# A change to a kernel

A Trainium2 kernel in raw Bass for eight cores. Each change is traced through the code before it is run; then its result is given, and at the end why.

## The inputs

From the reference program:

~~~python
D_MODEL = 1024
BATCH = 8
SEQ = 2048
DEPTH = 2
N_MIXERS = 2
N_RET_LAYERS = (DEPTH + 1) // 2
N_DSA_LAYERS = DEPTH // 2
RET_HEADS = 4
RET_DK = D_MODEL // RET_HEADS
RET_DV = 2 * RET_DK
RET_CHUNK = 128
RET_IN = 2 * RET_HEADS * RET_DK + 2 * RET_HEADS * RET_DV
ATT_HEADS = 8
ATT_DH = D_MODEL // ATT_HEADS
ATT_KV_HEADS = 2
IDX_HEADS = 8
IDX_DH = 64
TOPK_MAX = 256
Q_BLOCK = 64
DSA_IN = (ATT_HEADS * ATT_DH + 2 * ATT_KV_HEADS * ATT_DH
          + IDX_HEADS * IDX_DH + IDX_DH + IDX_HEADS)
D_FF = 4 * D_MODEL
ROPE_THETA = 10000.0
EPS = 1e-6
def setup_inputs(seed: int = 0) -> dict:
    key = jax.random.key(seed)
    ks = jax.random.split(key, 16)
    nrm = lambda k, shape, scale: jax.random.normal(k, shape, jnp.float32) * scale
    gain = lambda k, shape: 1.0 + 0.02 * jax.random.normal(k, shape, jnp.float32)
    x = jax.random.normal(ks[0], (BATCH, SEQ, D_MODEL), jnp.float32)
    positions = jnp.broadcast_to(jnp.arange(SEQ, dtype=jnp.int32), (BATCH, SEQ))
    return {
        "x": x,
        "positions": positions,
        "attn_norm": gain(ks[1], (DEPTH, D_MODEL)),
        "ret_w_in": nrm(ks[2], (N_RET_LAYERS, D_MODEL, RET_IN), D_MODEL ** -0.5),
        "ret_out_norm": gain(ks[3], (N_RET_LAYERS, RET_HEADS, RET_DV)),
        "ret_w_out": nrm(ks[4], (N_RET_LAYERS, RET_HEADS * RET_DV, D_MODEL), (RET_HEADS * RET_DV) ** -0.5),
        "dsa_w_in": nrm(ks[5], (N_DSA_LAYERS, D_MODEL, DSA_IN), D_MODEL ** -0.5),
        "dsa_q_norm": gain(ks[6], (N_DSA_LAYERS, ATT_DH)),
        "dsa_k_norm": gain(ks[7], (N_DSA_LAYERS, ATT_DH)),
        "dsa_kidx_norm": gain(ks[8], (N_DSA_LAYERS, IDX_DH)),
        "dsa_w_out": nrm(ks[9], (N_DSA_LAYERS, ATT_HEADS * ATT_DH, D_MODEL), (ATT_HEADS * ATT_DH) ** -0.5),
        "mlp_norm": gain(ks[10], (DEPTH, D_MODEL)),
        "mlp_w_up": nrm(ks[11], (DEPTH, D_MODEL, D_FF), D_MODEL ** -0.5),
        "mlp_w_down": nrm(ks[12], (DEPTH, D_FF, D_MODEL), D_FF ** -0.5),
    }
~~~

## The kernel

This version passes the check below. Parts that the changes do not touch are left out, as marked.

~~~python
import math
import numpy as np
import concourse.bass as bass
import concourse.mybir as mybir
from concourse.bass_utils import run_bass_kernel_spmd
F32 = mybir.dt.float32
BF16 = mybir.dt.bfloat16
I32 = mybir.dt.int32
ALU = mybir.AluOpType
AF = mybir.ActivationFunctionType
AX = mybir.AxisListType
NCORES = 8
S = 2048
D = 1024
NT = S // 128
KT = D // 128
DFF = 4096
EPS = 1e-6
RH, RDK, RDV = 4, 256, 512
RET_IN = 6144
AH, ADH, AG = 8, 128, 2
IH, IDH = 8, 64
DSA_IN = 2120
TOPK = 256
NBIS = 16
NEG = -30000.0
TWO_PI = 2 * math.pi
FG = 1024
NJ = FG // 128
NG = DFF // FG
NQK = (AH + AG) * ADH
WSC = IH ** -0.5 * IDH ** -0.5
HT = NT // 2
HS = S // 2
RUNS = [(0, 0), (0, 1), (1, 0), (1, 1)]
CH = {0: (0, 512, 4, 128, True), 1: (512, 1024, 4, 128, True), 2: (1024, 1536, 2, 128, True),
      3: (1536, 2048, 8, 64, False), 4: (2048, DSA_IN, 1, 64, True)}
CH_ORDER = [3, 4, 2, 0, 1]
WIN_AT = {3: 0, 2: 1, 0: 0, 1: 1, 4: 2}
HEADS = ["D", "AD", "AP", "AD", "AP", "AD", "DP", "AD"]
WO = 8
NWO = WO + NBIS + 1
CBC = NWO + NBIS + 1
KB = 1024
BASE = 16512
def cost(u):
    kind = u[0]
    if kind == "ix":
        return 0.7 * min(4, u[1] + 1 - 4 * u[2]) / 4
    if kind == "bi":
        return 1.0 + 0.13 * (u[1] + 1)
    return {"up": 1.7, "dn": 1.7, "oT": 1.5, "oM": 3.4, "nT": 0.5, "dt": 1.2, "dP": 1.8, "dR": 0.8, "dT": 0.4,
            "v": 1.7, "g": 1.7, "s": 0.3, "st": 0.6, "o": 1.0, "qk": 1.7, "kt": 0.9, "bp": 4.0, "bf": 3.0, "L": 0.6, "P": 0.6, "ev": 1.5, "op": 2.2}.get(kind, 0.0)
def merge(*streams, lead=1.0):
    streams = [s for s in streams if s]
    total = [sum(cost(u) for u in s) or 1.0 for s in streams]
    total[-1] *= lead
    at, done = [0] * len(streams), [0.0] * len(streams)
    out = []
    while True:
        best = None
        for i, s in enumerate(streams):
            if at[i] < len(s) and (best is None or done[i] * total[best] < done[best] * total[i]):
                best = i
        if best is None:
            return out
        u = streams[best][at[best]]
        out.append(u)
        done[best] += cost(u)
        at[best] += 1
def work_retention():
    def qk(h, tb):
        u = []
        for w in range(2):
            u += [("qk", h, w, tb, 0), ("qk", h, w, tb, 1), ("rope", h, w, tb)]
        return u
    def chunks(h):
        def pre(c):
            return [("v", h, c), ("g", h, c), ("s", h, c), ("st", h, c)]
        u = pre(0)
        for c in range(NT):
            if c + 1 < NT:
                u += pre(c + 1)
            u.append(("o", h, c))
        return u
    def tables(tb):
        return [("rt", tb, f, i) for f in "sc" for i in range(1, 8)]
    out, ready = [("rload",), ("lq", 0), ("lv", 0)], []
    for t in range(NT + 2):
        if t < NT:
            out.append(("n", 0, t))
            out += tables(t // 4)[t % 4 * 4:t % 4 * 4 + 4]
        if t >= 2:
            out.append(("nT", 0, t - 2))
            if (t - 2) % 4 == 3:
                ready += qk(0, (t - 2) // 4) + [("kt", 0, (t - 2) // 4)]
        out += ready[:2]
        ready = ready[2:]
    out += [("lq", 1)] + ready
    for h in range(RH):
        loads = ([("lv", h + 1)] if h + 1 < RH else []) + ([("lq", h + 2)] if h + 2 < RH else [])
        beside = []
        if h + 1 < RH:
            for tb in range(4):
                beside += qk(h + 1, tb) + ([("kt", h + 1, tb - 1)] if tb else [])
            beside.append(("kt", h + 1, 3))
        out += loads + merge(chunks(h), beside)
    return out
def with_norm(units, i, fed):
    out, wait = [], []
    for u in units:
        out.append(u)
        if u in fed:
            out.append(("n", i, fed[u]))
            wait.append(fed[u])
            if len(wait) > 2:
                out.append(("nT", i, wait.pop(0)))
    return out + [("nT", i, t) for t in wait]
def work_ret_out(half):
    tiles = list(range(half * HT, half * HT + HT))
    u = [("oT", tiles[0])]
    for t in tiles:
        if t + 1 in tiles:
            u.append(("oT", t + 1))
        u += [("oM", t, 0), ("oM", t, 1)]
    return with_norm(u, 1, {("oM", t, 1): t for t in tiles})
def work_mlp(l, half):
    run = RUNS.index((l, half))
    out = []
    for g in range(NG):
        G = run * NG + g
        for j in range(NJ):
            for tb in range(2):
                out.append(("up", G, j, tb))
                if g == 0 and run:
                    if j < HT // 2:
                        out.append(("xl", run, 2 * j + tb))
                if (j, tb) == (0, 1) and G:
                    out.append(("lm", G, 3))
                if (j, tb) == (4, 1) and G + 1 < 4 * NG:
                    out.append(("lm", G + 1, 0))
        down = []
        for part in range(2):
            for t in range(HT):
                down.append(("dn", G, part, t))
                if (part, t) == (0, 0) and G + 1 < 4 * NG:
                    down.append(("lm", G + 1, 1))
                if (part, t) == (1, 0) and G + 1 < 4 * NG:
                    down.append(("lm", G + 1, 2))
        if l == 0 and g == NG - 1:
            down = [("lg", 2, half)] + with_norm(down, 2, {("dn", G, 1, t): half * HT + t for t in range(HT)})
        out += down
    return out
def work_tables():
    return [("dtl",)] + [("dt", f, i) for f in ("sa", "ca", "si", "ci") for i in range(8)] + [("dts",)]
def work_project(half):
    tiles = range(half * HT, half * HT + HT)
    units = [(half, c, t) for c in CH_ORDER for t in tiles]
    out = [("tl", half)]
    for i in range(len(units) + 3):
        if i < len(units):
            h, c, t = units[i]
            out.append(("dP",) + units[i])
            if t == half * HT and c in (4, 0):
                out.append(("wl", half, 0 if c == 4 else 1))
        if 1 <= i < len(units) + 1:
            out.append(("dR",) + units[i - 1])
        if i >= 3:
            out.append(("dT",) + units[i - 3])
    return out + [("ld", half)]
def work_attend(half):
    tiles = list(range(half * HT, half * HT + HT))
    def index(qt):
        return [u for kb in range(qt // 4 + 1) for u in [("ix", qt, kb, hi) for hi in range(IH)] + [("ixf", qt, kb)]]
    def select(qt):
        return [("bp", qt)] + ([("bi", qt, k) for k in range(NBIS)] if qt >= 2 else []) + [("bf", qt)]
    def attend(qt):
        pairs = [(g, kt) for g in range(AG) for kt in range(qt + 1)]
        u = []
        for i in range(len(pairs) + 2):
            if i < len(pairs):
                u.append(("L", qt) + pairs[i])
            if i >= 2:
                g, kt = pairs[i - 2]
                u.append(("P", qt, g, kt))
                if kt == qt:
                    u.append(("ev", qt, g))
        return u
    out = []
    for e in tiles[0::2]:
        prepare = index(e) + index(e + 1)
        first, second = select(e), select(e + 1)
        for i in range(max(len(first), len(second)) - 1):
            prepare += first[i:i + 1] * (i < len(first) - 1) + second[i:i + 1] * (i < len(second) - 1)
        before = attend(e - 2) + attend(e - 1) if e - 2 in tiles else []
        out += merge(prepare, before) + [first[-1], second[-1]]
    out += [("xb", tiles[0]), ("xb", tiles[1])] + attend(tiles[-2]) + attend(tiles[-1])
    last = [("lg", 3, half), ("xb", tiles[2])]
    for qt in tiles:
        last += [("xb", qt + 3)] if qt + 3 in tiles else []
        last += [("op", qt, 0), ("op", qt, 1)]
    return out + with_norm(last, 3, {("op", t, 1): t for t in tiles})
PHASES = [
    work_retention(),
    [("lro",)] + [("lm", 0, i) for i in range(4)] + work_ret_out(0),
    merge(work_mlp(0, 0), work_ret_out(1) + work_tables() + [("wl", 0, c) for c in (3, 4, 2)]),
    merge(work_mlp(0, 1), work_project(0) + work_attend(0) + [("wl", 1, c) for c in (3, 4, 2)], lead=1.1),
    merge(work_mlp(1, 0), work_project(1) + work_attend(1)),
    work_mlp(1, 1),
]
ORDER = [u for phase in PHASES for u in phase]
RING_OF = {"v": "chunk", "g": "chunk", "s": "chunk", "st": "chunk", "o": "chunk", "qk": "qk", "oM": "out", "up": "mlp",
           "dn": "mlp", "dP": "dsa", "ix": "dsa", "L": "dsa", "op": "dsa", "pv": "pv", "on": "on", "nT": "tp",
           "kt": "tp", "oT": "tp", "dT": "tp", "bf": "tp"}
RINGS = [
# ... lines 216 to 222 left out
def fillings(u):
    kind = u[0]
    if kind == "st":
        return [u + (i,) for i in range(2)] if u[2] < NT - 1 else []
    if kind == "oT":
        return [u + (0,), u + (1,)]
    if kind == "bf":
        return [u + (k8,) for k8 in range(0, u[1] + 1, 8)]
    if kind == "P":
        return [("pv", u[1], u[2]), ("on", u[1], u[2])] if u[3] == 0 else []
    return [u] if kind in RING_OF else []
def bank_plan():
    bank, before, last = {}, {}, {}
# ... lines 236 to 246 left out
BANK, BEFORE = bank_plan()
def keys(*kinds):
    return [u for u in ORDER if u[0] in kinds]
class Mark:
    def __init__(self, nc, label, names, step=1):
        self.sem = nc.alloc_semaphore(label)
        self.step = step
        self.names = list(names)
        self.value = {name: (i + 1) * step for i, name in enumerate(self.names)}
    def at(self, *name):
        return self.sem, self.value[name[0] if len(name) == 1 else name]
    def up(self):
        return self.sem, self.step
def bc3(ap2d, n):
    return ap2d.unsqueeze(1).to_broadcast([ap2d.shape[0], n, ap2d.shape[1]])
def bc_last(ap2d, m):
    return ap2d.unsqueeze(2).to_broadcast([ap2d.shape[0], ap2d.shape[1], m])
ALL_INPUTS = [("x", [S, D], F32), ("positions", [S], I32), ("attn_norm", [2, D], F32),
# ... lines 265 to 269 left out
def build():
    nc = bass.Bass("TRN2", target_bir_lowering=False)
    dram = {name: nc.dram_tensor(name, shape, dty, kind="ExternalInput").ap() for name, shape, dty in ALL_INPUTS}
    K = {name: nc.dram_tensor(name, list(arr.shape), BF16 if arr.dtype != np.float32 else F32,
                              kind="ExternalInput").ap() for name, arr in consts().items()}
    out = nc.dram_tensor("out", [S, D], F32, kind="ExternalOutput").ap()
    xs0 = nc.dram_tensor("xs0", [S, D], F32, kind="Internal").ap()
    xs1 = nc.dram_tensor("xs1", [S, D], F32, kind="Internal").ap()
    xs2 = nc.dram_tensor("xs2", [S, D], F32, kind="Internal").ap()
    og = nc.dram_tensor("og", [S, RH * RDV], BF16, kind="Internal").ap()
    tabs = {f: nc.dram_tensor("tab_" + f, [128, NT * w], F32, kind="Internal").ap()
            for f, w in (("sa", 64), ("ca", 64), ("si", 32), ("ci", 32))}
    ret_w_in, ret_w_out = dram["ret_w_in"][0], dram["ret_w_out"][0]
    dsa_w_in, dsa_w_out = dram["dsa_w_in"][0], dram["dsa_w_out"][0]
    def rows(ap, t):
        return ap[t * 128:(t + 1) * 128, :]
    def sb(name, at, shape, dtype):
        return nc.alloc_sbuf_tensor_at(name, [128] + shape, dtype, offset=BASE + int(at * KB))
# ... lines 288 to 298 left out
    wall = sb("wall", 2.625, [NT, IH], F32)
    gq = sb("gq", 3.125, [ADH], F32)
    gk = sb("gk", 3.625, [ADH], F32)
    gki = sb("gki", 4.125, [IDH], F32)
    cos = sb("cos", 4.5, [S], F32)
    sin = sb("sin", 12.5, [S], F32)
    kdv = sb("kdv", 20.5, [RH], F32)
    epsq = sb("epsq", 20.75, [RH], F32)
    gain_o = sb("gain_o", 24.5, [RH, RDV], F32)
    maskT = sb("maskT", 32.5, [128], BF16)
    inv = sb("inv", 32.75, [1], F32)
    hT0 = sb("hT0", 33.5, [KT, S], BF16)
    wq = [sb("wq%d" % i, 65.5 + 4 * i, [KT, RDK], BF16) for i in range(2)]
    wk = [sb("wk%d" % i, 73.5 + 4 * i, [KT, RDK], BF16) for i in range(2)]
    wv = [sb("wv%d" % i, 81.5 + 8 * i, [KT, RDV], BF16) for i in range(2)]
    wg = [sb("wg%d" % i, 97.5 + 8 * i, [KT, RDV], BF16) for i in range(2)]
    qT2 = [sb("qT2%d" % i, 113.5 + 8 * i, [2, S], BF16) for i in range(2)]
    kT2 = [sb("kT2%d" % i, 129.5 + 8 * i, [2, S], BF16) for i in range(2)]
    ktm = [sb("ktm%d" % i, 145.5 + 8 * i, [NT, RDK], BF16) for i in range(2)]
    Tst = sb("Tst", 161.5, [2, RDV], F32)
    Sbf = [sb("Sbf%d" % i, 165.5 + 2 * i, [2, RDV], BF16) for i in range(2)]
    tm = [[sb("tm%d%d" % (i, j), 169.5 + 8 * i + 2 * j, [512], F32) for j in range(4)] for i in range(2)]
    vb = [sb("vb%d" % i, 185.5 + i, [RDV], BF16) for i in range(3)]
    sg = [sb("sg%d" % i, 188.5 + 2 * i, [RDV], F32) for i in range(3)]
    sgg = [sb("sgg%d" % i, 194.5 + 2 * i, [RDV], F32) for i in range(3)]
    sTm = [sb("sTm%d" % i, 200.5 + 0.25 * i, [128], BF16) for i in range(3)]
    ogs = [sb("ogs%d" % i, 201.5 + i, [RDV], BF16) for i in range(2)]
    ojunk = sb("ojunk", 203.5, [RDV], BF16)
    posi = sb("posi", 121.5, [S], I32)
    posf = sb("posf", 137.5, [S], F32)
    ra0 = sb("ra0", 153.5, [512], F32)
    rki = sb("rki", 155.5, [512], I32)
    rkf = sb("rkf", 157.5, [512], F32)
    xb0 = [sb("xb0%d" % i, (69.5, 77.5, 89.5)[i], [D], F32) for i in range(3)]
    xacc = sb("xacc", 4.5, [HT, D], F32)
    uT = sb("uT", 36.5, [NJ, HS], BF16)
    wup = [sb("wup%d" % i, 52.5 + 8 * i, [KT, FG // 2], BF16) for i in range(2)]
    wdn = [sb("wdn%d" % i, 68.5 + 8 * i, [NJ, 512], BF16) for i in range(2)]
    rl = [sb("rl%d" % i, 84.5 + 2 * i, [512], F32) for i in range(2)]
    hTh = [[sb("hT%d%d" % (i, half), 88.5 + 16 * half, [KT, HS], BF16) for half in range(2)] for i in range(1, 4)]
    gain = [sb("gain%d" % i, (93.5, 176.5, 180.5, 190.5)[i], [D], F32) for i in range(4)]
    hb = [[sb("hb%d%d" % (i, j), (105.5, 190.5, 184.5, 194.5)[i] + 2 * j, [D], BF16) for j in range((3, 3, 3, 2)[i])]
          for i in range(4)]
    rwo = sb("rwo", 120.5, [2 * KT, D], BF16)
    ogb = [sb("ogb%d" % i, 152.5 + 4 * i, [RH * RDV], BF16) for i in range(2)]
    ogT = [sb("ogT%d" % i, 160.5 + 4 * i, [2 * KT, 128], BF16) for i in range(2)]
    xr = [sb("xr%d" % i, 168.5 + 4 * i, [D], F32) for i in range(2)]
    ft = {f: sb("ft_" + f, at, [NT, w], F32) for f, w, at in (("sa", 64, 120.5), ("ca", 64, 124.5),
                                                              ("si", 32, 128.5), ("ci", 32, 130.5))}
    da0 = sb("da0", 132.5, [NT, 64], F32)
    dki = sb("dki", 136.5, [NT, 64], I32)
    dkf = sb("dkf", 140.5, [NT, 64], F32)
    dposi = sb("dposi", 144.5, [NT], I32)
# ... lines 352 to 364 left out
    rt = [[sb("rt%d%d" % (i, j), 196.5 + 4 * i + j, [256], F32) for j in range(4)] for i in range(2)]
# ... lines 366 to 374 left out
    pf = [nc.alloc_psum_tensor("pf%d" % i, [128, 512], F32) for i in range(8)]
    def pb(fill):
        return pf[BANK[fill]][:].bitcast(BF16)
    def hT(i, t):
        if i == 0:
            return hT0[:, :, t * 128:(t + 1) * 128]
        return hTh[i - 1][t // HT][:, :, t % HT * 128:(t % HT + 1) * 128]
    def mark(label, names, step=1):
        return Mark(nc, label, names, step)
    def slots(label, n, names):
        names = list(names)
        return [Mark(nc, "%s%d" % (label, i), names[i::n], 16) for i in range(n)]
    tiles = range(NT)
    norms = [u[1:] for u in keys("n")]
    x0in = slots("x0in", 3, tiles)
    cin = mark("cin", ["all"], 16 * 9)
    posin = mark("posin", ["all"], 32)
    gin = [mark("gin%d" % i, range(2), 16) for i in range(4)]
    nsq = mark("nsq", norms)
    nre = mark("nre", norms)
    nrs = mark("nrs", norms)
    nhb = mark("nhb", norms)
    fills = [f for u in ORDER for f in fillings(u) if RING_OF[f[0]] == "tp"]
    tpd = mark("tpd", fills)
# ... lines 399 to 407 left out
    ropes = [u[1:] for u in keys("rope")]
    rope_at = {u: i for i, u in enumerate(ropes)}
    ro_a = mark("ro_a", [u + (i,) for u in ropes for i in range(2)])
# ... lines 411 to 421 left out
    o_p = mark("o_p", [u[1:] for u in keys("o")])
# ... lines 423 to 425 left out
    o_g = mark("o_g", [u[1:] for u in keys("o")])
    o_st = slots("o_st", 2, [u[1:] for u in keys("o")])
    rwoin = mark("rwoin", ["all"], 16)
    ogin = slots("ogin", 2, tiles)
# ... lines 430 to 474 left out
    def bis_vector(u):
        qt = u[1]
        if u[0] == "bp":
            if qt < 2:
                return ["diag"]
            return ["min", "diag", "max", "range", "widths"] + (["neg", "start"] if qt % 2 else ["start"])
        if u[0] == "bi":
            return [] if qt % 2 else [(u[2], i) for i in range(3)]
        return (["tau"] if qt >= 2 else []) + ["mask"]
# ... lines 484 to 497 left out
    xbin = slots("xbin", 4, tiles)
    xbst = slots("xbst", 4, tiles)
    emptied = {"v": v_c, "g": g_s, "s": s_m, "st": kv_a, "o": o_g, "qk": qk_s, "oM": om_a, "up": up_r, "dn": dn_a,
               "dP": dp_c, "ix": ix_s, "L": l_e, "op": op_a, "pv": ev_d, "on": ev_d}
    def x_tile(i, t):
        if i == 0:
            return xb0[t % 3][:]
        if i == 3:
            return xb[t % 4][:]
        if i == 1 and t >= HT:
            return xr[t % 2][:]
        return xacc[:, t % HT, :]
    def slot(i, t):
        return t % len(hb[i])
    def ready(u):
        half, c, t = u
        _, _, nh, hd, _ = CH[c]
        f = "a" if hd == 128 else "i"
        m = dp_at[u]
        x3 = raw[m % 3][:, 0:nh * hd].rearrange("p (h d) -> p h d", h=nh)
        to = qkr[m % 2][:, 0:nh * hd].rearrange("p (h d) -> p h d", h=nh)
        return x3, nh, hd // 2, tb_["c" + f][:, t % HT, :], tb_["s" + f][:, t % HT, :], to
    def products(u):
        _, _, nh, hd, _ = CH[u[1]]
        return [r[:, 0:nh * hd // 2].rearrange("p (h d) -> p h d", h=nh) for r in rt[dp_at[u] % 2]]
    def index_keys(qt, kb):
        return kb * 512, min((qt + 1) * 128, (kb + 1) * 512)
    def sync_program(sp):
        for u in ORDER:
            kind = u[0]
            if kind == "rload":
                sp.dma_start(out=posi[:], in_=dram["positions"].partition_broadcast(128)).then_inc(posin.sem, 16)
                sp.dma_start(out=inv[:], in_=K["inv128"]).then_inc(posin.sem, 16)
                sp.dma_start(out=gain[0][:], in_=dram["attn_norm"][0].partition_broadcast(128)).then_inc(gin[0].sem, 16)
                sp.dma_start(out=ident[:], in_=K["ident"]).then_inc(cin.sem, 16)
                sp.dma_start(out=kdv[:], in_=K["kdv"]).then_inc(cin.sem, 16)
                sp.dma_start(out=epsq[:], in_=K["epsq"]).then_inc(cin.sem, 16)
                sp.dma_start(out=maskT[:], in_=K["maskT"]).then_inc(cin.sem, 16)
                sp.dma_start(out=gain_o[:], in_=dram["ret_out_norm"][0].rearrange("h d -> (h d)").partition_broadcast(
                    128)).then_inc(cin.sem, 16)
                sp.dma_start(out=negm[:], in_=K["negm"]).then_inc(cin.sem, 16)
                sp.dma_start(out=pw2[:], in_=K["pw2"].partition_broadcast(128)).then_inc(cin.sem, 16)
                sp.dma_start(out=gk[:], in_=dram["dsa_k_norm"][0].partition_broadcast(128)).then_inc(cin.sem, 16)
                sp.dma_start(out=gki[:], in_=dram["dsa_kidx_norm"][0].partition_broadcast(128)).then_inc(cin.sem, 16)
                sp.dma_start(out=gq[:], in_=dram["dsa_q_norm"][0].partition_broadcast(128)).then_inc(*gqin.up())
            elif kind == "n" and u[1] == 0:
                t = u[2]
                if t >= 3:
                    sp.wait_ge(*nhb.at(0, t - 3))
                sp.dma_start(out=xb0[t % 3][:], in_=rows(dram["x"], t)).then_inc(*x0in[t % 3].up())
            elif kind == "o":
                _, h, c = u
                sp.wait_ge(*o_g.at(h, c))
                sp.dma_start(out=og[c * 128:(c + 1) * 128, h * RDV:(h + 1) * RDV], in_=ogs[c % 2][:]).then_inc(
                    *o_st[c % 2].up())
            elif kind == "lro":
                sp.wait_ge(*o_g.at(RH - 1, NT - 1))
                sp.wait_ge(*o_st[0].at(RH - 1, NT - 2))
                sp.wait_ge(*o_st[1].at(RH - 1, NT - 1))
                sp.dma_start(out=gain[1][:], in_=dram["mlp_norm"][0].partition_broadcast(128)).then_inc(gin[1].sem, 16)
            elif kind == "oT":
                t = u[1]
                if t >= 2:
                    sp.wait_ge(*tpd.at("oT", t - 2, 1))
                    sp.wait_ge(*xain[t % 2].at(t - 2))
                sp.dma_start(out=ogb[t % 2][:], in_=rows(og, t)).then_inc(*ogin[t % 2].up())
                if t < HT:
                    sp.dma_start(out=xacc[:, t, :], in_=rows(dram["x"], t)).then_inc(*xain[t % 2].up())
                else:
                    if t >= HT + 2:
                        sp.wait_ge(*nhb.at(1, t - 2))
                        sp.wait_ge(*xrst[t % 2].at(t - 2))
                    sp.dma_start(out=xr[t % 2][:], in_=rows(dram["x"], t)).then_inc(*xain[t % 2].up())
            elif kind == "oM" and u[1] >= HT and u[2] == 1:
                t = u[1]
                sp.wait_ge(*om_a.at(t, 1))
                sp.dma_start(out=rows(xs0, t), in_=xr[t % 2][:]).then_inc(*xrst[t % 2].up())
            elif kind == "dtl":
                sp.wait_ge(*om_p.at(NT - 1, 1))
                with nc.allow_non_contiguous_dma(reason="positions by tile"):
                    sp.dma_start(out=dposi[:], in_=dram["positions"].rearrange("(t p) -> p t", p=128)).then_inc(
                        dtin.sem, 16)
                sp.dma_start(out=inva[:], in_=K["inv64"].partition_broadcast(128)).then_inc(dtin.sem, 16)
                sp.dma_start(out=invi[:], in_=K["inv32"].partition_broadcast(128)).then_inc(dtin.sem, 16)
            elif kind == "dts":
                for f in ("sa", "ca", "si", "ci"):
                    sp.wait_ge(*dtrig.at(f))
                    sp.dma_start(out=tabs[f], in_=ft[f][:].rearrange("p t d -> p (t d)")).then_inc(dtst.sem, 16)
            elif kind == "lg":
                _, i, half = u
                if i == 2:
                    if half:
                        sp.wait_ge(*tpd.at("bf", HT - 1, 0))
                    sp.dma_start(out=gain[2][:], in_=dram["attn_norm"][1].partition_broadcast(128)).then_inc(
                        gin[2].sem, 16)
                else:
                    sp.wait_ge(*l_p.at(half * HT + HT - 1, 1, half * HT + HT - 1))
                    sp.dma_start(out=gain[3][:], in_=dram["mlp_norm"][1].partition_broadcast(128)).then_inc(
                        gin[3].sem, 16)
            elif kind == "xl":
                _, run, tl = u
                l, half = RUNS[run]
                if tl % 4 == 0:
                    sp.wait_ge(*xst[tl // 4].at(run - 1))
                    if run < 3:
                        sp.wait_ge(*nhb.at(2, RUNS[run - 1][1] * HT + tl + 3))
                t = half * HT + tl
                if l == 0:
                    sp.wait_ge(*xrst[t % 2].at(t))
                else:
                    sp.wait_ge(*xbst[t % 4].at(t))
                sp.dma_start(out=xacc[:, tl, :], in_=rows((xs0, xs2)[l], t)).then_inc(xin[tl // 4].sem, 16)
            elif kind == "dn" and u[1] % NG == NG - 1 and u[2] == 1:
                _, G, _, tl = u
                l, half = RUNS[G // NG]
                sp.wait_ge(*dn_a.at(G, 1, tl))
                sp.dma_start(out=rows((xs1, out)[l], half * HT + tl), in_=xacc[:, tl, :]).then_inc(xst[tl // 4].sem, 16)
            elif kind == "tl":
                half = u[1]
                if half == 0:
                    sp.wait_ge(*dtst.at("all"))
                sp.wait_ge(*nhb.at(2, half * HT + HT - 1))
                sp.wait_ge(*tpd.at("nT", 2, half * HT + HT - 1))
                for f in ("ca", "sa", "ci", "si"):
                    w = HT * (64 if f[1] == "a" else 32)
                    sp.dma_start(out=tb_[f][:].rearrange("p t d -> p (t d)"),
                                 in_=tabs[f][:, half * w:(half + 1) * w]).then_inc(tbin.sem, 16)
            elif kind == "xb":
                qt = u[1]
# ... lines 627 to 645 left out
    def tensor_program(pe):
        def fresh(f):
            if BEFORE[f] is not None:
                kind = BEFORE[f][0]
                if RING_OF[kind] == "tp":
                    pe.wait_ge(*tev.at(*BEFORE[f]))
                else:
                    m = ix_c if kind == "ix" and HEADS[BEFORE[f][3]] == "AP" else emptied[kind]
                    pe.wait_ge(*m.at(*BEFORE[f][1:]))
            return pf[BANK[f]][:].bitcast(BF16) if RING_OF[f[0]] == "tp" else pf[BANK[f]]
        def block_ready(i, t0):
            pe.wait_ge(tev.sem, max(tev.value["nT", i, t] for t in range(t0, t0 + 4)))
        for u in ORDER:
# ... lines 659 to 789 left out
            elif kind == "dT":
# ... lines 791 to 795 left out
                for i in range({0: 4, 1: 4, 2: 2, 3: 4, 4: 1}[c]):
                    ins = pe.transpose(out=to[:, i * 128:(i + 1) * 128],
                                       in_=qkr[dp_at[u[1:]] % 2][:, i * 128:(i + 1) * 128], identity=ident[:])
                ins.then_inc(*tpd.up())
            elif kind == "ix":
                _, qt, kb, hi = u
                k0, k1 = index_keys(qt, kb)
                po = 64 * (hi % 2)
                if (qt % HT, kb, hi) == (0, 0, 0):
                    pe.wait_ge(tev.sem, max(tev.value[f] for f in fills if f[0] == "dT" and f[1] == qt // HT))
                pe.matmul(out=fresh(u)[:, 0:k1 - k0], lhsT=qiT[po:po + 64, hi // 2, qt % HT * 128:(qt % HT + 1) * 128],
                          rhs=kiT[po:po + 64, k0:k1], start=True, stop=True).then_inc(*ix_p.up())
            elif kind == "bf":
                qt = u[1]
                pe.wait_ge(*b_d.at(qt, "mask"))
                for k8 in range(0, qt + 1, 8):
                    to = fresh(u + (k8,))
                    for j in range(min(8, qt + 1 - k8)):
                        ins = pe.transpose(out=to[:, j * 128:(j + 1) * 128],
                                           in_=nmask[qt % 2][:, (k8 + j) * 128:(k8 + j + 1) * 128], identity=ident[:])
                    ins.then_inc(*tpd.up())
            elif kind == "L":
                _, qt, g, kt = u
                pe.wait_ge(*tev.at("bf", qt, kt // 8 * 8))
                bank = fresh(u)
                pe.matmul(out=bank[:], lhsT=kT[:, g, kt * 128:(kt + 1) * 128],
                          rhs=qT[:, qt % HT, 4 * g:4 * g + 4, :].rearrange("p h q -> p (h q)"), start=True, stop=False)
                pe.matmul(out=bank[:].rearrange("p (h q) -> p h q", h=4), lhsT=ident[:],
                          rhs=bc3(nmT[qt % 2][:, kt, :], 4), start=False, stop=True).then_inc(*l_p.up())
            elif kind == "P":
                _, qt, g, kt = u
                n = pair_at[u[1:]]
                pe.wait_ge(*l_e.at(qt, g, kt))
                if kt == 0:
                    pv, on = fresh(("pv", qt, g)), fresh(("on", qt, g))
                pe.matmul(out=pv[:], lhsT=vtm[:, kt, g * ADH:(g + 1) * ADH], rhs=ebuf[n % 3][:], start=(kt == 0),
                          stop=(kt == qt))
                pe.matmul(out=on[:], lhsT=ones[:], rhs=ebuf[n % 3][:], start=(kt == 0),
                          stop=(kt == qt)).then_inc(*p_p.up())
            elif kind == "op":
                _, qt, half = u
# ... lines 837 to 844 left out
    def scalar_program(act):
        ups = {u[1:]: i for i, u in enumerate(keys("up"))}
        up_list = [u[1:] for u in keys("up")]
        for u in ORDER:
            kind = u[0]
            if kind == "rt" and u[3] == 7:
                _, tb, f, _ = u
                sl = slice(tb * 512, (tb + 1) * 512)
                act.wait_ge(*rtab.at(tb, f, 7))
                act.activation(out=(sin if f == "s" else cos)[:, sl], in_=ra0[:], func=AF.Sin).then_inc(*rtrig.up())
            elif kind == "n":
                _, i, t = u
                if i == 0:
                    act.wait_ge(*x0in[t % 3].at(t))
                elif i == 1:
                    act.wait_ge(*om_a.at(t, 1))
                elif i == 2:
                    act.wait_ge(*dn_a.at((t // HT) * NG + NG - 1, 1, t % HT))
                    if t == HT:
                        act.wait_ge(*tpd.at("bf", HT - 1, 0))
                        act.wait_ge(*l_p.at(HT - 1, 1, HT - 1))
                else:
# ... lines 867 to 871 left out
                if t >= n:
                    act.wait_ge(*tpd.at("nT", i, t - n))
                if t >= 3:
                    act.wait_ge(*nhb.at(i, t - 3))
                act.activation(out=hb[i][slot(i, t)][:], in_=x_tile(i, t), func=AF.Square, scale=1.0 / 32.0,
                               accum_out=nst[i][t % 3][:, 0:1]).then_inc(*nsq.up())
            elif kind == "nT":
                _, i, t = u
                act.wait_ge(*tpd.at(*u))
                if i == 2 and t % HT == 0:
                    act.wait_ge(*up_p.at((t // HT) * NG + NG - 1, NJ - 1, 1))
                if i == 3 and t % HT == 0:
                    act.wait_ge(*b_d.at(t + HT - 1, "mask"))
                act.copy(out=hT(i, t), in_=pb(u).rearrange("p (k n) -> p k n", k=KT)).then_inc(*tev.up())
            elif kind == "kt":
                _, h, c4 = u
                act.wait_ge(*tpd.at(*u))
                if h >= 2 and c4 == 0:
                    act.wait_ge(*kv_p.at(h - 2, NT - 2, 1))
                act.copy(out=ktm[h % 2][:, c4 * 4:(c4 + 1) * 4, :],
                         in_=pb(u).rearrange("p (c d) -> p c d", c=4)).then_inc(*tev.up())
            elif kind == "v":
# ... lines 894 to 896 left out
                if n >= 3:
                    act.wait_ge(*o_p.at((n - 3) // NT, (n - 3) % NT))
                if n == 0:
                    act.wait_ge(*cin.at("all"))
                act.activation(out=vb[n % 3][:], in_=pf[BANK[u]][:], func=AF.Copy, scale=kdv[:, h:h + 1]).then_inc(
                    *v_c.up())
            elif kind == "g":
# ... lines 904 to 906 left out
                if n >= 3:
                    act.wait_ge(*g_g.at((n - 3) // NT, (n - 3) % NT))
                act.activation(out=sg[n % 3][:], in_=pf[BANK[u]][:], func=AF.Silu).then_inc(*g_s.up())
            elif kind == "st" and u[2] > 0:
                _, h, c = u
                cd = (1.0 - 2.0 ** (-5.0 - h)) ** 128
                if c >= 2:
                    act.wait_ge(*o_p.at(h, c - 2))
                for dti in range(2):
                    act.wait_ge(*kv_a.at(h, c - 1, dti))
# ... lines 917 to 1056 left out
    def vector_program(dve):
# ... lines 1058 to 1076 left out
        for u in ORDER:
# ... lines 1078 to 1106 left out
            elif kind == "rope":
# ... lines 1108 to 1110 left out
                A, B = pf[BANK["qk", h, w, tb, 0]], pf[BANK["qk", h, w, tb, 1]]
# ... lines 1112 to 1312 left out
    def gpsimd_program(pool):
# ... lines 1314 to 1319 left out
        for u in ORDER:
            kind = u[0]
            if kind == "n":
                _, i, t = u
                st = nst[i][t % 3]
                pool.wait_ge(*nsq.at(i, t))
                pool.tensor_scalar(out=st[:, 1:2], in0=st[:, 0:1], scalar1=EPS, scalar2=None, op0=ALU.add).then_inc(
                    *nre.up())
                pool.wait_ge(*nre.at(i, t))
                pool.tensor_tensor(out=st[:, 2:3], in0=st[:, 1:2], in1=mhalf[:, 0:1], op=ALU.pow).then_inc(*nrs.up())
            elif kind in ("lq", "lv"):
                h, first = u[1], 0 if kind == "lq" else 2
                if h == 1:
                    pool.wait_ge(*nhb.at(0, NT - 1))
                if h >= 2:
                    pool.wait_ge(*(qk_p.at(h - 2, 1, 3, 1) if kind == "lq" else o_p.at(h - 2, NT - 1)))
                for w, (to, c0, wd) in enumerate(((wq, h * RDK, RDK), (wk, 1024 + h * RDK, RDK),
                                                  (wv, 2048 + h * RDV, RDV), (wg, 4096 + h * RDV, RDV))):
                    if w // 2 * 2 == first:
                        pool.dma_start(out=to[h % 2][:], in_=ret_w_in[:, c0:c0 + wd].rearrange(
                            "(k p) f -> p k f", p=128)).then_inc(*lwin[w][h % 2].up())
            elif kind == "rope":
# ... lines 1342 to 1344 left out
                if h >= 2:
                    pool.wait_ge(*o_p.at(h - 2, NT - 1))
                pool.tensor_tensor(out=to[:, 0, sl], in0=t[0][:], in1=t[1][:], op=ALU.subtract).then_inc(*ro_a.up())
                pool.tensor_tensor(out=to[:, 1, sl], in0=t[2][:], in1=t[3][:], op=ALU.add).then_inc(*ro_a.up())
            elif kind == "g":
                _, h, c = u
                n = h * NT + c
                pool.wait_ge(*g_s.at(h, c))
                if n >= 3:
                    pool.wait_ge(*o_g.at((n - 3) // NT, (n - 3) % NT))
                pool.tensor_tensor(out=sgg[n % 3][:], in0=sg[n % 3][:], in1=gain_o[:, h, :], op=ALU.mult).then_inc(
                    *g_g.up())
            elif kind == "st" and u[2] == 0:
                h = u[1]
                if h:
                    pool.wait_ge(*t_b.at(h - 1, NT - 1))
                pool.memset(Tst[:], 0.0).then_inc(*t_z.up())
            elif kind == "o":
                _, h, c = u
                st = ost[c % 2]
                pool.wait_ge(*o_q.at(h, c))
                pool.tensor_scalar(out=st[:, 1:2], in0=st[:, 0:1], scalar1=epsq[:, h:h + 1], scalar2=None,
                                   op0=ALU.add).then_inc(*o_e.up())
                pool.wait_ge(*o_e.at(h, c))
                pool.tensor_tensor(out=st[:, 2:3], in0=st[:, 1:2], in1=mhalf[:, 0:1], op=ALU.pow).then_inc(*o_r.up())
            elif kind == "lro":
                pool.wait_ge(*o_g.at(RH - 1, NT - 1))
                pool.dma_start(out=rwo[:], in_=ret_w_out.rearrange("(j p) n -> p j n", p=128)).then_inc(*rwoin.up())
            elif kind == "lm":
                _, G, part = u
                l, g = RUNS[G // NG][0], G % NG
                if part < 2:
                    if G:
                        pool.wait_ge(*up_p.at(G - 1, 4 * part + 3, 1))
                    c0 = g * FG + part * FG // 2
                    pool.dma_start(out=wup[part][:], in_=dram["mlp_w_up"][l][:, c0:c0 + FG // 2].rearrange(
                        "(k p) f -> p k f", p=128)).then_inc(*wupin[part].up())
                else:
# ... lines 1383 to 1397 left out
            elif kind == "wl":
# ... lines 1399 to 1401 left out
                elif half == 0:
                    pool.wait_ge(*nhb.at(1, NT - 1))
                    pool.wait_ge(*xrst[0].at(NT - 2))
                    pool.wait_ge(*xrst[1].at(NT - 1))
# ... lines 1406 to 1416 left out
            elif kind == "dR":
# ... lines 1418 to 1424 left out
                if m >= 2:
                    pool.wait_ge(*rp_p.at(*dps[m - 2], 5))
                    pool.wait_ge(*tpd.at("dT", *dps[m - 2]))
                pool.tensor_tensor(out=tv[0], in0=x1, in1=cb, op=ALU.mult).then_inc(*rp_p.up())
                pool.tensor_tensor(out=tv[1], in0=x2, in1=sb_, op=ALU.mult).then_inc(*rp_p.up())
# ... lines 1430 to 1473 left out
_CONSTS = None
def consts():
    global _CONSTS
    if _CONSTS is None:
# ... lines 1478 to 1491 left out
        _CONSTS = c
# ... lines 1493 to 1512 left out
~~~

## The check

Each version is built for the chip and then run in the instruction-level simulator with its race detector on. The run must end, and the outputs must be finite and agree with the reference within bounds. A version can fail by a data race, a semaphore race, a deadlock, NaN or inf, wrong values, a read of memory that it has not written, or a refusal by the build. The simulator fills memory that was never written with NaN and refuses most reads of bytes that still belong to an earlier tile. The race detector takes semaphore waits and drains, with what follows from them, as order. Queue order serves between TensorE's matmuls and transposes, except in the row-tile case below; on another engine it does not order a compute instruction's write after an earlier compute instruction's read, whatever the distance. It also counts as data races, when nothing orders them, two engines on one PSUM bank and 32-partition quadrant, reads included; two matmuls from different row tiles of one tiling mode into one bank and quadrant; and two Pool instructions in which different Q7 cores both read or both write the same 16 partitions, the cores being counted from each operand's start partition. A wait on an engine's compute instruction covers its earlier compute instructions. Most reads of SBUF or PSUM bytes last written under another tensor's name are refused, padding included.

## Change 1, to the kernel above

~~~diff
--- before.py
+++ after.py
@@ -51,9 +51,11 @@
         return 1.0 + 0.13 * (u[1] + 1)
     return {"up": 1.7, "dn": 1.7, "oT": 1.5, "oM": 3.4, "nT": 0.5, "dt": 1.2, "dP": 1.8, "dR": 0.8, "dT": 0.4,
             "v": 1.7, "g": 1.7, "s": 0.3, "st": 0.6, "o": 1.0, "qk": 1.7, "kt": 0.9, "bp": 4.0, "bf": 3.0, "L": 0.6, "P": 0.6, "ev": 1.5, "op": 2.2}.get(kind, 0.0)
-def merge(*streams, lead=1.0):
+def startup(u):
+    return {"n": 2.0, "rt": 0.2}.get(u[0], cost(u))
+def merge(*streams, lead=1.0, price=cost):
     streams = [s for s in streams if s]
-    total = [sum(cost(u) for u in s) or 1.0 for s in streams]
+    total = [sum(price(u) for u in s) or 1.0 for s in streams]
     total[-1] *= lead
     at, done = [0] * len(streams), [0.0] * len(streams)
     out = []
@@ -66,7 +68,7 @@
             return out
         u = streams[best][at[best]]
         out.append(u)
-        done[best] += cost(u)
+        done[best] += price(u)
         at[best] += 1
 def work_retention():
     def qk(h, tb):
@@ -74,37 +76,54 @@
         for w in range(2):
             u += [("qk", h, w, tb, 0), ("qk", h, w, tb, 1), ("rope", h, w, tb)]
         return u
-    def chunks(h):
-        def pre(c):
-            return [("v", h, c), ("g", h, c), ("s", h, c), ("st", h, c)]
-        u = pre(0)
-        for c in range(NT):
-            if c + 1 < NT:
-                u += pre(c + 1)
-            u.append(("o", h, c))
+    def chunks():
+        def pre(n):
+            h, c = divmod(n, NT)
+            u = [("v", h, c), ("g", h, c), ("s", h, c), ("st", h, c)]
+            if c == 0 and 1 <= h < RH - 1:
+                u.append(("lv", h + 1))
+            if (h, c) == (RH - 1, 2):
+                u.append(("lrw",))
+            if (h, c) == (RH - 1, 10):
+                u += [("lro",), ("og", 0), ("og", 1)]
+            return u
+        u = [[] for _ in range(4 * RH)]
+        for n in range(NT * RH):
+            if n == 0:
+                u[0] += pre(0)
+            if n + 1 < NT * RH:
+                u[n // 4] += pre(n + 1)
+            u[n // 4].append(("o",) + divmod(n, NT))
         return u
     def tables(tb):
         return [("rt", tb, f, i) for f in "sc" for i in range(1, 8)]
-    out, ready = [("rload",), ("lq", 0), ("lv", 0)], []
-    for t in range(NT + 2):
-        if t < NT:
-            out.append(("n", 0, t))
-            out += tables(t // 4)[t % 4 * 4:t % 4 * 4 + 4]
-        if t >= 2:
-            out.append(("nT", 0, t - 2))
-            if (t - 2) % 4 == 3:
-                ready += qk(0, (t - 2) // 4) + [("kt", 0, (t - 2) // 4)]
-        out += ready[:2]
-        ready = ready[2:]
-    out += [("lq", 1)] + ready
-    for h in range(RH):
-        loads = ([("lv", h + 1)] if h + 1 < RH else []) + ([("lq", h + 2)] if h + 2 < RH else [])
-        beside = []
-        if h + 1 < RH:
-            for tb in range(4):
-                beside += qk(h + 1, tb) + ([("kt", h + 1, tb - 1)] if tb else [])
-            beside.append(("kt", h + 1, 3))
-        out += loads + merge(chunks(h), beside)
+    out = [("rload",)]
+    norm = {t: [("n", 0, t)] + tables(t // 4)[t % 4 * 4:t % 4 * 4 + 4] for t in range(NT)}
+    for t in range(6):
+        out += norm[t] + {1: [("lq", 0)], 3: [("lv", 0)]}.get(t, []) + ([("nT", 0, t - 2)] if t >= 2 else [])
+    steps = [(h, tb) for h in range(RH) for tb in range(4)]
+    chunk = chunks()
+    made = 0
+    def make(upto):
+        nonlocal made
+        u = []
+        while made < min(upto, len(steps)):
+            h, tb = steps[made]
+            u += qk(h, tb)
+            if tb == 3 and h + 2 < RH:
+                u.append(("lq", h + 2))
+            u.append(("kt", h, tb))
+            made += 1
+        return u
+    for s in range(-1, len(steps)):
+        rest = []
+        for t in range(4 * s + 10, min(4 * s + 14, NT + 2)):
+            if s < 3:
+                rest += (norm[t] if t < NT else []) + [("nT", 0, t - 2)]
+        if s == 2:
+            rest += [("lq", 1), ("lv", 1)]
+        work = chunk[s] if s >= 0 else []
+        out += merge(work, make(s + (2 if s < 3 else 3)), rest, price=startup if s < 3 else cost)
     return out
 def with_norm(units, i, fed):
     out, wait = [], []
@@ -122,6 +141,8 @@
     for t in tiles:
         if t + 1 in tiles:
             u.append(("oT", t + 1))
+        if t + 2 < NT:
+            u.append(("og", t + 2))
         u += [("oM", t, 0), ("oM", t, 1)]
     return with_norm(u, 1, {("oM", t, 1): t for t in tiles})
 def work_mlp(l, half):
@@ -202,7 +223,7 @@
     return out + with_norm(last, 3, {("op", t, 1): t for t in tiles})
 PHASES = [
     work_retention(),
-    [("lro",)] + [("lm", 0, i) for i in range(4)] + work_ret_out(0),
+    [("lm", 0, i) for i in range(4)] + work_ret_out(0),
     merge(work_mlp(0, 0), work_ret_out(1) + work_tables() + [("wl", 0, c) for c in (3, 4, 2)]),
     merge(work_mlp(0, 1), work_project(0) + work_attend(0) + [("wl", 1, c) for c in (3, 4, 2)], lead=1.1),
     merge(work_mlp(1, 0), work_project(1) + work_attend(1)),
@@ -302,47 +323,47 @@
     gki = sb("gki", 4.125, [IDH], F32)
     cos = sb("cos", 4.5, [S], F32)
     sin = sb("sin", 12.5, [S], F32)
-    kdv = sb("kdv", 20.5, [RH], F32)
-    epsq = sb("epsq", 20.75, [RH], F32)
+    kdv = sb("kdv", 4.4375, [RH], F32)
+    epsq = sb("epsq", 4.46875, [RH], F32)
     gain_o = sb("gain_o", 24.5, [RH, RDV], F32)
     maskT = sb("maskT", 32.5, [128], BF16)
     inv = sb("inv", 32.75, [1], F32)
     hT0 = sb("hT0", 33.5, [KT, S], BF16)
     wq = [sb("wq%d" % i, 65.5 + 4 * i, [KT, RDK], BF16) for i in range(2)]
     wk = [sb("wk%d" % i, 73.5 + 4 * i, [KT, RDK], BF16) for i in range(2)]
-    wv = [sb("wv%d" % i, 81.5 + 8 * i, [KT, RDV], BF16) for i in range(2)]
+    wv = [sb("wv%d" % i, (144.5, 89.5)[i], [KT, RDV], BF16) for i in range(2)]
     wg = [sb("wg%d" % i, 97.5 + 8 * i, [KT, RDV], BF16) for i in range(2)]
-    qT2 = [sb("qT2%d" % i, 113.5 + 8 * i, [2, S], BF16) for i in range(2)]
-    kT2 = [sb("kT2%d" % i, 129.5 + 8 * i, [2, S], BF16) for i in range(2)]
-    ktm = [sb("ktm%d" % i, 145.5 + 8 * i, [NT, RDK], BF16) for i in range(2)]
-    Tst = sb("Tst", 161.5, [2, RDV], F32)
-    Sbf = [sb("Sbf%d" % i, 165.5 + 2 * i, [2, RDV], BF16) for i in range(2)]
-    tm = [[sb("tm%d%d" % (i, j), 169.5 + 8 * i + 2 * j, [512], F32) for j in range(4)] for i in range(2)]
-    vb = [sb("vb%d" % i, 185.5 + i, [RDV], BF16) for i in range(3)]
-    sg = [sb("sg%d" % i, 188.5 + 2 * i, [RDV], F32) for i in range(3)]
-    sgg = [sb("sgg%d" % i, 194.5 + 2 * i, [RDV], F32) for i in range(3)]
-    sTm = [sb("sTm%d" % i, 200.5 + 0.25 * i, [128], BF16) for i in range(3)]
-    ogs = [sb("ogs%d" % i, 201.5 + i, [RDV], BF16) for i in range(2)]
-    ojunk = sb("ojunk", 203.5, [RDV], BF16)
-    posi = sb("posi", 121.5, [S], I32)
-    posf = sb("posf", 137.5, [S], F32)
-    ra0 = sb("ra0", 153.5, [512], F32)
-    rki = sb("rki", 155.5, [512], I32)
-    rkf = sb("rkf", 157.5, [512], F32)
-    xb0 = [sb("xb0%d" % i, (69.5, 77.5, 89.5)[i], [D], F32) for i in range(3)]
+    qT2 = [sb("qT2%d" % i, (120.5, 81.5)[i], [2, S], BF16) for i in range(2)]
+    kT2 = [sb("kT2%d" % i, (128.5, 152.5)[i], [2, S], BF16) for i in range(2)]
+    ktm = [sb("ktm%d" % i, (136.5, 196.5)[i], [NT, RDK], BF16) for i in range(2)]
+    Tst = sb("Tst", 160.5, [2, RDV], F32)
+    Sbf = [sb("Sbf%d" % i, 164.5 + 2 * i, [2, RDV], BF16) for i in range(2)]
+    tm = [[sb("tm%d%d" % (i, j), 168.5 + 8 * i + 2 * j, [512], F32) for j in range(4)] for i in range(2)]
+    vb = [sb("vb%d" % i, 113.5 + i, [RDV], BF16) for i in range(3)]
+    sg = [sb("sg%d" % i, 184.5 + 2 * i, [RDV], F32) for i in range(3)]
+    sgg = [sb("sgg%d" % i, 190.5 + 2 * i, [RDV], F32) for i in range(3)]
+    sTm = [sb("sTm%d" % i, 119.5 + 0.25 * i, [128], BF16) for i in range(3)]
+    ogs = [sb("ogs%d" % i, 116.5 + i, [RDV], BF16) for i in range(2)]
+    ojunk = sb("ojunk", 118.5, [RDV], BF16)
+    posi = sb("posi", 81.5, [S], I32)
+    posf = sb("posf", 152.5, [S], F32)
+    ra0 = sb("ra0", 196.5, [512], F32)
+    rki = sb("rki", 198.5, [512], I32)
+    rkf = sb("rkf", 200.5, [512], F32)
+    xb0 = [sb("xb0%d" % i, (69.5, 77.5, 89.5, 93.5)[i], [D], F32) for i in range(4)]
     xacc = sb("xacc", 4.5, [HT, D], F32)
     uT = sb("uT", 36.5, [NJ, HS], BF16)
     wup = [sb("wup%d" % i, 52.5 + 8 * i, [KT, FG // 2], BF16) for i in range(2)]
     wdn = [sb("wdn%d" % i, 68.5 + 8 * i, [NJ, 512], BF16) for i in range(2)]
     rl = [sb("rl%d" % i, 84.5 + 2 * i, [512], F32) for i in range(2)]
     hTh = [[sb("hT%d%d" % (i, half), 88.5 + 16 * half, [KT, HS], BF16) for half in range(2)] for i in range(1, 4)]
-    gain = [sb("gain%d" % i, (93.5, 176.5, 180.5, 190.5)[i], [D], F32) for i in range(4)]
+    gain = [sb("gain%d" % i, (20.5, 176.5, 180.5, 190.5)[i], [D], F32) for i in range(4)]
     hb = [[sb("hb%d%d" % (i, j), (105.5, 190.5, 184.5, 194.5)[i] + 2 * j, [D], BF16) for j in range((3, 3, 3, 2)[i])]
           for i in range(4)]
     rwo = sb("rwo", 120.5, [2 * KT, D], BF16)
-    ogb = [sb("ogb%d" % i, 152.5 + 4 * i, [RH * RDV], BF16) for i in range(2)]
+    ogb = [sb("ogb%d" % i, 168.5 + 4 * i, [RH * RDV], BF16) for i in range(2)]
     ogT = [sb("ogT%d" % i, 160.5 + 4 * i, [2 * KT, 128], BF16) for i in range(2)]
-    xr = [sb("xr%d" % i, 168.5 + 4 * i, [D], F32) for i in range(2)]
+    xr = [sb("xr%d" % i, 152.5 + 4 * i, [D], F32) for i in range(2)]
     ft = {f: sb("ft_" + f, at, [NT, w], F32) for f, w, at in (("sa", 64, 120.5), ("ca", 64, 124.5),
                                                               ("si", 32, 128.5), ("ci", 32, 130.5))}
     da0 = sb("da0", 132.5, [NT, 64], F32)
@@ -386,7 +407,7 @@
         return [Mark(nc, "%s%d" % (label, i), names[i::n], 16) for i in range(n)]
     tiles = range(NT)
     norms = [u[1:] for u in keys("n")]
-    x0in = slots("x0in", 3, tiles)
+    x0in = slots("x0in", 4, tiles)
     cin = mark("cin", ["all"], 16 * 9)
     posin = mark("posin", ["all"], 32)
     gin = [mark("gin%d" % i, range(2), 16) for i in range(4)]
@@ -501,7 +522,7 @@
                "dP": dp_c, "ix": ix_s, "L": l_e, "op": op_a, "pv": ev_d, "on": ev_d}
     def x_tile(i, t):
         if i == 0:
-            return xb0[t % 3][:]
+            return xb0[t % 4][:]
         if i == 3:
             return xb[t % 4][:]
         if i == 1 and t >= HT:
@@ -526,9 +547,11 @@
         for u in ORDER:
             kind = u[0]
             if kind == "rload":
+                for t in range(3):
+                    sp.dma_start(out=xb0[t][:], in_=rows(dram["x"], t)).then_inc(*x0in[t].up())
+                sp.dma_start(out=gain[0][:], in_=dram["attn_norm"][0].partition_broadcast(128)).then_inc(gin[0].sem, 16)
                 sp.dma_start(out=posi[:], in_=dram["positions"].partition_broadcast(128)).then_inc(posin.sem, 16)
                 sp.dma_start(out=inv[:], in_=K["inv128"]).then_inc(posin.sem, 16)
-                sp.dma_start(out=gain[0][:], in_=dram["attn_norm"][0].partition_broadcast(128)).then_inc(gin[0].sem, 16)
                 sp.dma_start(out=ident[:], in_=K["ident"]).then_inc(cin.sem, 16)
                 sp.dma_start(out=kdv[:], in_=K["kdv"]).then_inc(cin.sem, 16)
                 sp.dma_start(out=epsq[:], in_=K["epsq"]).then_inc(cin.sem, 16)
@@ -541,25 +564,26 @@
                 sp.dma_start(out=gki[:], in_=dram["dsa_kidx_norm"][0].partition_broadcast(128)).then_inc(cin.sem, 16)
                 sp.dma_start(out=gq[:], in_=dram["dsa_q_norm"][0].partition_broadcast(128)).then_inc(*gqin.up())
             elif kind == "n" and u[1] == 0:
-                t = u[2]
-                if t >= 3:
-                    sp.wait_ge(*nhb.at(0, t - 3))
-                sp.dma_start(out=xb0[t % 3][:], in_=rows(dram["x"], t)).then_inc(*x0in[t % 3].up())
+                t = u[2] + 3
+                if t < NT:
+                    if t >= 4:
+                        sp.wait_ge(*nhb.at(0, t - 4))
+                    sp.dma_start(out=xb0[t % 4][:], in_=rows(dram["x"], t)).then_inc(*x0in[t % 4].up())
             elif kind == "o":
                 _, h, c = u
                 sp.wait_ge(*o_g.at(h, c))
                 sp.dma_start(out=og[c * 128:(c + 1) * 128, h * RDV:(h + 1) * RDV], in_=ogs[c % 2][:]).then_inc(
                     *o_st[c % 2].up())
             elif kind == "lro":
-                sp.wait_ge(*o_g.at(RH - 1, NT - 1))
-                sp.wait_ge(*o_st[0].at(RH - 1, NT - 2))
-                sp.wait_ge(*o_st[1].at(RH - 1, NT - 1))
+                sp.wait_ge(*ro_a.at(*ropes[-1], 1))
                 sp.dma_start(out=gain[1][:], in_=dram["mlp_norm"][0].partition_broadcast(128)).then_inc(gin[1].sem, 16)
-            elif kind == "oT":
+            elif kind == "og":
                 t = u[1]
+                sp.wait_ge(*o_st[t % 2].at(RH - 1, t))
                 if t >= 2:
                     sp.wait_ge(*tpd.at("oT", t - 2, 1))
                     sp.wait_ge(*xain[t % 2].at(t - 2))
+                    sp.wait_ge(*o_g.at(RH - 1, NT - 1))
                 sp.dma_start(out=ogb[t % 2][:], in_=rows(og, t)).then_inc(*ogin[t % 2].up())
                 if t < HT:
                     sp.dma_start(out=xacc[:, t, :], in_=rows(dram["x"], t)).then_inc(*xain[t % 2].up())
@@ -855,7 +879,7 @@
             elif kind == "n":
                 _, i, t = u
                 if i == 0:
-                    act.wait_ge(*x0in[t % 3].at(t))
+                    act.wait_ge(*x0in[t % 4].at(t))
                 elif i == 1:
                     act.wait_ge(*om_a.at(t, 1))
                 elif i == 2:
@@ -1331,6 +1355,7 @@
                 h, first = u[1], 0 if kind == "lq" else 2
                 if h == 1:
                     pool.wait_ge(*nhb.at(0, NT - 1))
+                    pool.wait_ge(*tpd.at("nT", 0, NT - 1))
                 if h >= 2:
                     pool.wait_ge(*(qk_p.at(h - 2, 1, 3, 1) if kind == "lq" else o_p.at(h - 2, NT - 1)))
                 for w, (to, c0, wd) in enumerate(((wq, h * RDK, RDK), (wk, 1024 + h * RDK, RDK),
@@ -1367,12 +1392,14 @@
                                    op0=ALU.add).then_inc(*o_e.up())
                 pool.wait_ge(*o_e.at(h, c))
                 pool.tensor_tensor(out=st[:, 2:3], in0=st[:, 1:2], in1=mhalf[:, 0:1], op=ALU.pow).then_inc(*o_r.up())
-            elif kind == "lro":
-                pool.wait_ge(*o_g.at(RH - 1, NT - 1))
+            elif kind == "lrw":
+                pool.wait_ge(*o_p.at(RH - 2, NT - 1))
                 pool.dma_start(out=rwo[:], in_=ret_w_out.rearrange("(j p) n -> p j n", p=128)).then_inc(*rwoin.up())
             elif kind == "lm":
                 _, G, part = u
                 l, g = RUNS[G // NG][0], G % NG
+                if G == 0:
+                    pool.wait_ge(*o_g.at(RH - 1, NT - 1))
                 if part < 2:
                     if G:
                         pool.wait_ge(*up_p.at(G - 1, 4 * part + 3, 1))
~~~

### Trace

1. The diff, hunk by hunk.
 - `startup`, `merge(price=)`: weights for interleaving only.
 - `chunks()`: one stream over all heads in 16 groups. It carries `lv`, `lrw`, `lro`, `og 0`, `og 1`. `make` interleaves qk/rope/kt, `rest` the norms.
 - `work_ret_out`: emits `og t+2`. PHASES drops its own `lro`.
 - SBUF: moves kdv, epsq, wv0, qT2, kT2, ktm, Tst, Sbf, tm, vb, sg, sgg, sTm, ogs, ojunk, posi, posf, ra0/rki/rkf, gain0, ogb, xr. xb0 has four slots.
 - `x0in`: four slots, with three tiles loaded in `rload`.
 - SP: `lro` waits on `ro_a` instead of `o_g` and both final `o_st`. `og` takes over the loads of `oT`.
 - Pool: `lq`/`lv` 1 also wait for `nT 0 15`; `lrw` loads rwo; `lm` G=0 waits for `o_g`.

2. Startup order. Tiles 0 to 5 come first, with nT 0..3. At s=-1 `make(1)` emits step (0,0), which needs nT 0..3, beside t=6..9 (nT 4..7). At s=0 step (0,1) uses nT 4..7; at s=1 (0,2) uses 8..11; at s=2 (0,3) uses 12..15, emitted at s=1. Tables of block tb lie in norms 4tb..4tb+3, ahead of each step. SP at `n 0 0` loads tile 3 into slot 3; at `n 0 1` it loads tile 4 into slot 0 after `nhb.at(0, 0)`; at `n 0 12` it loads tile 15. Every wait looks backward.

3. Can `s(0,4)`, at the end of group 0, precede its rope? Group 0 costs 25.5 and `s(0,4)` is next at 23.6, or 0.925. Step (0,1) costs 7.7; kt is emitted at 6.8/7.7 = 0.883. The smaller fraction goes first, so both ropes and kt precede `s(0,4)`. Group 1: 19.3/21.2 = 0.910 against 0.883, the same. The first qk of block 1 is emitted well before `v(0,4)` at 0.79. PE's own waits in `s`, `v` and `st` are in left-out lines and cannot be checked.

4. Deadlock in `lv 2`? It follows `st(1,0)` and waits for `o_p.at(0, 15)`, the next unit: a forward wait. At s=3 the make stream costs 15.4 and its last kt is emitted at 14.5/15.4 = 0.942, while `lv` is due at 20.2/21.2 = 0.953. So no rope stands between them on Pool, and `o(0,15)` needs nothing that Pool does later. `lv 3` at s=7: 0.883 against 0.953. `lq 2` and `lq 3` wait for a qk already emitted. No cycle in the printed lines.

5. Head boundary. `st(1,1)` on ACT writes Sbf[1] with no `o_p` wait, and PE's `st(1,0)` now precedes `o(0,15)`, which reads Sbf[1]. However, ACT first evacuates `v(1,1)`, and PE computed that after `o(0,15)`. A read of that PSUM result needs PE's completion, which covers the earlier matmul. The wait itself is on a left-out line.

6. Layout in KiB. gki ends at 4.375, kdv is 4.4375 to 4.453, epsq ends before 4.5. gain0 20.5 to 24.5 meets gain_o. qT2[1] 81.5, wv1 89.5, wg0 97.5, wg1 105.5, vb 113.5, ogs 116.5 to 118.5, ojunk to 119.5, sTm to 120.25, qT2[0] 120.5, kT2[0] 128.5, ktm0 136.5, wv0 144.5, kT2[1] 152.5, Tst 160.5, Sbf 164.5, tm 168.5, sg 184.5, sgg 190.5, ktm1 196.5 to 204.5: disjoint among live tensors. posi lies on qT2[1], posf on kT2[1], ra0 on ktm1; these are written in head 1, behind ropes that read the finished tables. xb0 slots 2 and 3 lie on wv1, and hb0 on wg1: `nhb.at(0, 15)` and `tpd.at("nT", 0, 15)` close both.

7. `lrw`: rwo is 120.5 to 152.5, over qT2[0], kT2[0], ktm0 and wv0, all of head 2. `pool.wait_ge(*o_p.at(RH - 2, NT - 1))` comes after every PE read of them, and head 3 uses index 1. Ordered.

8. `lro`, `og 0`, `og 1` follow `pre(58)` in group 14. The last rope, step 15, is made at s=13. ogb (168.5 to 176.5) and gain1 (176.5 to 180.5) lie on tm, and xacc tiles 0 and 1 on cos: `ro_a.at(*ropes[-1], 1)` ends these reads. Later `og` wait for `o_g(3,15)`, which covers sin, gain_o, hT0 and kT2[1] under xr. Rows of og: `o_st[t % 2].at(RH - 1, t)` orders each read after its own store.

9. The removed waits: `o_st[0].at(RH - 1, NT - 2)` and `o_st[1].at(RH - 1, NT - 1)`. Besides the DRAM rows, they ordered the end of the DMA reads of ogs. `o_g(3,15)` says that ogs was written, and DVE itself need only wait for the previous use of a slot. Who writes 116.5 to 118.5 next? hTh[0][1] starts at 104.5 with 2 KiB per k, so its k=6 row is 116.5 to 118.5. Tile t sits at 116.5 + 0.25(t-8): tiles 8..11 lie on ogs[0], 12..15 on ogs[1]. The writer is `act.copy(out=hT(i, t), ...)` for `nT 1 t`.

10. Is the store of o(3,14), which reads ogs[0], ordered before `nT(1,8)`? The units of the second half are oT8, oT9, og10, oM8, n8, oT10, og11, oM9, n9, oT11, og12, oM10, n10, nT8. ACT's printed branch for nT waits for `tpd` only, with extra waits for i=2 and i=3. Behind that tpd PE has passed oT11, hence `ogin` of tile 11, hence SP's waits up to og11: `o_st[0].at(3, 10)` and `o_st[1].at(3, 11)`. The value for (3,14) is first waited for at og14, behind which only oT14 stands, and that comes just before nT11. So nT8, nT9 and nT10 can write ogs[0] with no order after the store's read.

11. Does another path cover it? The loads og8 to og11 were issued from SP after the store, and their completion is awaited. The Trainium skill's DMA page says that completion is not FIFO per issuing engine, and that a dependent DMA needs the first one's semaphore. The same page does say that within one queue of one SDMA engine a later completion implies that an earlier descriptor has finished reading; the check takes order from semaphore waits and drains, so that does not serve. DVE waits for `o_st` two chunks back at most, to reuse a slot; no chunk 16 exists to ask for (3,14). MLP units beside it hold no `o_st` wait in the printed code, and `lm` waits for `o_g`. ogs[1] is ordered: nT12 follows oT15, whose og15 waited for (3,15).

12. Remaining places. ogT on Tst and Sbf is written after `tpd` of oT, behind PE's `o(3,15)`. hb1 on sgg follows om_a. xr at 152.5 is released by the `xrst` waits in `wl`; DSA tensors on left-out lines cannot be placed. bank_plan is left out.

13. Forecast. Scheduling shows no cycle in the printed lines, and the values should be right because the store ends long before in practice. The first fault expected is the race between the DMA read of ogs[0] for o(3,14) and ACT's write of hT for tile 8. It rests on the removed `o_st` waits and on the move of ogs under the second half of hT1. The remaining doubt is whether a detector counts a later DMA of the same queue as order.

Verdict before the run: it fails with a data race (chance of passing: 20 in 100).

### Result

The version deadlocked.

~~~text
DeadlockException: Deadlock detected!
simulate(): machine quiescent with 5 timeline(s) still parked — deadlock:
  Core 0: SP waits for an instruction of its own.
  Core 0: SP is stuck at I-459 (EventSemaphore, just before kernel.py:594): xrst0 (Sem155) is 0 and must be >= 16. SP I-462 (DMACopy, kernel.py:598) would add 16, but comes 3 instructions after this wait, on the same engine; 3 more instructions would add to it.
  Core 0: DVE is stuck at I-20772 (EventSemaphore, just before kernel.py:1187): dn_p (Sem166) is 6 and must be >= 7. PE I-4996 (Matmult, kernel.py:798) would add 1, but comes 27 instructions after I-4969, where PE is stuck; 249 more instructions would add to it.
  Core 0: ACT is stuck at I-15685 (EventSemaphore, just before kernel.py:959): tpd (Sem114) is 62 and must be >= 63. PE I-4978 (Matmult, kernel.py:764) would add 1, but comes 9 instructions after I-4969, where PE is stuck; 153 more instructions would add to it.
  Core 0: PE is stuck at I-4969 (EventSemaphore, just before kernel.py:764): ogin1 (Sem152) is 80 and must be >= 96. SP I-467 (DMACopy, kernel.py:587) would add 16, but comes 8 instructions after I-459, where SP is stuck; 2 more instructions would add to it.
  Core 0: PL is stuck at I-24900 (EventSemaphore, just before kernel.py:1413): dn_p (Sem166) is 6 and must be >= 8. PE I-4996 (Matmult, kernel.py:798) would add 1, but comes 27 instructions after I-4969, where PE is stuck; 249 more instructions would add to it.
~~~

## Trying a fix

SP waits for `xrst0` >= 16, the store of tile 8, which only SP I-462 adds, three instructions later. `work_ret_out` now emits `og t+2` before `oM t`. `og 10` issues its ogb load, then waits for `xrst[0].at(8)`, but SP issues that store at `oM 8 1`. PE waits for `ogin1` >= 96, tile 11 (I-467), behind the same wait; ACT, DVE and Pool wait for PE. A repair can put `og t+2` after `oM t 1` yet before `oT t+2`; dropping the `xrst` wait would let the load of tile 10 overwrite `xr`. Behind it stands the race of steps 9 to 11: ACT's `nT 1 8` writes ogs[0] without order after the store of o(3,14). It needs `o_st[0].at(RH - 1, NT - 2)` on ACT; ogs[1] is already ordered.

~~~diff
--- before.py
+++ after.py
@@ -142,7 +142,7 @@
         if t + 1 in tiles:
             u.append(("oT", t + 1))
+        u += [("oM", t, 0), ("oM", t, 1)]
         if t + 2 < NT:
             u.append(("og", t + 2))
-        u += [("oM", t, 0), ("oM", t, 1)]
     return with_norm(u, 1, {("oM", t, 1): t for t in tiles})
 def work_mlp(l, half):
@@ -907,4 +907,6 @@
                 if i == 3 and t % HT == 0:
                     act.wait_ge(*b_d.at(t + HT - 1, "mask"))
+                if i == 1 and t == HT:
+                    act.wait_ge(*o_st[0].at(RH - 1, NT - 2))
                 act.copy(out=hT(i, t), in_=pb(u).rearrange("p (k n) -> p k n", k=KT)).then_inc(*tev.up())
             elif kind == "kt":
~~~

`og 10` now follows `oM 8 1` and `n 1 8`, so its waits look backward, and `og 10` still precedes `oT 10`. `og` costs 0, so no other units change places. The added ACT wait asks for the final count of `o_st0`, whose stores SP issued in the first phase, so it cannot close a cycle. The remaining risk is a race on left-out lines, above all the DSA tensors over the moved `xr` and `ogb`. Chance of passing: 77 in 100.

The patched version passed the check.

The run confirms that moving `og` ends the cycle (not run on a chip). It goes further than needed: only the `xr` load and its `xrst` wait had to follow `oM t 1`; from og 10 on, the `ogb` load gives up its lead over `oM`. "only SP I-462 adds" is false: "3 more instructions would add to it". "without order" is false too; the load of tile 11, whose full count PE awaits before `nT 1 8`, orders that read, so the ACT wait is superfluous.

## Why change 1 failed

The rule comes from the code: an in-order engine may wait for a count that it adds itself only after it has issued the instruction that adds it. In the earlier kernel the `xrst` wait for tile 8 sat in `oT` 10, emitted at t = 9, after `oM 8 1`. A chip would hang too: each engine runs its own instruction stream, and the Trainium skill's page on debugging hangs lists unsatisfiable semaphore waits as a cause.

The trace in hindsight. Step 10 wrote out the very order, "oT8, oT9, og10, oM8", but took SP's waits up to og11 to be the `o_st` ones. Step 8 likewise stopped at `o_g(3,15)`. No step went down og's inherited branch to `if t >= HT + 2:` and asked who issues `xrst[0].at(8)`. The printed `oM` branch answers it: SP. Step 13's "no cycle in the printed lines" was therefore false, as is the same sentence at the end of step 4 if it is read beyond `lv` and `lq`, and step 2's backward check covered only the start.

The race forecast on `ogs[0]` was not reported, and the patched version's pass cannot settle it, since its ACT wait orders that pair in any case. Step 11 set aside the point that does: within one ring a later packet's write comes after an earlier packet's read. The store of o(3,14) and the later `ogb` loads are both 128-partition DMAs from SP, which the Trainium skill's DMA page spreads over the same 16 engines. `nT 1 8` stands behind the full count of tile 11's load, so the store had finished reading on each ring. The last sentence of step 10 and the race forecast in step 13 were therefore false.

To carry over. When a prefetch is emitted earlier in an in-order engine's program, list every wait that moves with it, the ones inside kept conditional branches included. Check that any count which the same engine produces is issued before the new position.
